# Compressed-attention scores: PSUM bank assignment, accumulation flags, matmul grouping and the Vector reads of the scores

A Trainium2 kernel in Tile, reviewed for correctness before it was run.

## The reference

~~~python
import jax, jax.numpy as jnp
from jax import lax
import numpy as np
D_MODEL = 1024
BATCH = 1
SEQ = 512
DEPTH = 1
D_MIX = D_MODEL
HEAD_DIM = 64
D_RWKV = D_MIX // 2
D_NSA = D_MIX - D_RWKV
RWKV_HEADS = D_RWKV // HEAD_DIM
NSA_Q_HEADS = D_NSA // HEAD_DIM
NSA_KV_HEADS = 2
NSA_GROUP = NSA_Q_HEADS // NSA_KV_HEADS
D_KV = NSA_KV_HEADS * HEAD_DIM
LORA_W = 64
LORA_A = 64
LORA_G = 128
RWKV_SIZES = (D_RWKV, D_RWKV, D_RWKV, LORA_W, LORA_A, LORA_G)
N_RWKV_COLS = sum(RWKV_SIZES)
CMP_BLOCK = 32
CMP_STRIDE = 16
CMP_HIDDEN = 256
SEL_BLOCK = 64
SEL_TOPK = 16
WINDOW = 512
Q_BLOCK = 128
NSA_SIZES = (D_NSA, D_KV, D_KV, D_KV, D_KV, D_KV, D_KV, 3 * NSA_Q_HEADS)
N_NSA_COLS = sum(NSA_SIZES)
N_IN = N_RWKV_COLS + N_NSA_COLS
D_FF = -(-8 * D_MODEL // (3 * 256)) * 256
NORM_EPS = 1e-6
GN_EPS = 64e-5
NEG = -1e30
BIG = 1e30
kernel_name = 'hybrid_rwkv7_nsa_block'
def _split(z, sizes):
    return jnp.split(z, [int(c) for c in np.cumsum(sizes)[:-1]], axis=-1)
def rms_norm(x, g):
    xf = x.astype(jnp.float32)
    y = xf * lax.rsqrt(jnp.mean(xf * xf, axis=-1, keepdims=True) + NORM_EPS)
    return (y * g).astype(x.dtype)
def alibi_slopes(n_heads):
    return 2.0 ** (-8.0 * jnp.arange(1, n_heads + 1, dtype=jnp.float32) / n_heads)
def swiglu(x, w_gate, w_up, w_down):
    return (jax.nn.silu(x @ w_gate) * (x @ w_up)) @ w_down
def rwkv7_time_mix(p, mu, w0, w2, a0, a2, g2, k_k, k_a, r_k, lnx_w, lnx_b):
    B, T, _ = p.shape
    H, N = RWKV_HEADS, HEAD_DIM
    p = p.astype(jnp.float32)
    p_prev = jnp.pad(p, ((0, 0), (1, 0), (0, 0)))[:, :-1]
    p = p + mu * (p_prev - p)
    r, k, v, dw, da, dg = _split(p, RWKV_SIZES)
    w_log = -jax.nn.softplus(-(w0 + jnp.tanh(dw) @ w2)) - 0.5
    decay = jnp.exp(-jnp.exp(w_log))
    a = jax.nn.sigmoid(a0 + da @ a2)
    g = jax.nn.sigmoid(dg) @ g2
    heads = lambda z: z.reshape(B, T, H, N)
    kk = heads(k * k_k)
    kk = kk / jnp.maximum(jnp.sqrt(jnp.sum(kk * kk, axis=-1, keepdims=True)), 1e-12)
    k = k * (1.0 + (a - 1.0) * k_a)
    r, k, v, decay, a = map(heads, (r, k, v, decay, a))
    xs = tuple(jnp.moveaxis(z, 1, 0) for z in (r, decay, k, v, -kk, kk * a))
    def step(S, inp):
        r_t, w_t, k_t, v_t, a_t, b_t = inp
        sa = jnp.einsum('bhvk,bhk->bhv', S, a_t)
        S = S * w_t[:, :, None, :] + sa[..., None] * b_t[:, :, None, :] + v_t[..., None] * k_t[:, :, None, :]
        return S, jnp.einsum('bhvk,bhk->bhv', S, r_t)
    S0 = jnp.zeros((B, H, N, N), jnp.float32)
    _, y = lax.scan(step, S0, xs)
    y = jnp.moveaxis(y, 0, 1)
    mean = jnp.mean(y, axis=-1, keepdims=True)
    var = jnp.mean(jnp.square(y - mean), axis=-1, keepdims=True)
    y = ((y - mean) * lax.rsqrt(var + GN_EPS)).reshape(B, T, D_RWKV) * lnx_w + lnx_b
    bonus = jnp.sum(r * k * r_k, axis=-1, keepdims=True) * v
    return (y + bonus.reshape(B, T, D_RWKV)) * g
def nsa_attention(p, pe_k, pe_v, ck1, ck2, cv1, cv2):
    B, T, _ = p.shape
    Hk, G, dk = NSA_KV_HEADS, NSA_GROUP, HEAD_DIM
    p = p.astype(jnp.float32)
    q, kc, vc, ks, vs, kw, vw, gl = _split(p, NSA_SIZES)
    q = q.reshape(B, T, Hk, G, dk) * (dk ** -0.5)
    gates = jax.nn.sigmoid(gl).reshape(B, T, Hk, G, 3)
    kv_heads = lambda z: z.reshape(B, T, Hk, dk)
    n_cmp = (T - CMP_BLOCK) // CMP_STRIDE + 1
    cmp_idx = np.arange(n_cmp)[:, None] * CMP_STRIDE + np.arange(CMP_BLOCK)[None, :]
    def compress(z, pe, w1, w2):
        blk = kv_heads(z)[:, cmp_idx] + pe[None, None, :, None, :]
        blk = jnp.transpose(blk, (0, 3, 1, 2, 4)).reshape(B, Hk, n_cmp, CMP_BLOCK * dk)
        return jax.nn.gelu(blk @ w1) @ w2
    k_cmp = compress(kc, pe_k, ck1, ck2)
    v_cmp = compress(vc, pe_v, cv1, cv2)
    cmp_start = np.arange(n_cmp) * CMP_STRIDE
    cmp_end = jnp.asarray(cmp_start + CMP_BLOCK - 1)
    n_sel = T // SEL_BLOCK
    top_k = min(SEL_TOPK, n_sel)
    sel_start = np.arange(n_sel) * SEL_BLOCK
    ov = np.clip(np.minimum(cmp_start[:, None] + CMP_BLOCK, sel_start[None, :] + SEL_BLOCK)
                 - np.maximum(cmp_start[:, None], sel_start[None, :]), 0, None) / CMP_STRIDE
    ov = jnp.asarray(ov, jnp.float32)
    k_sel = kv_heads(ks).reshape(B, n_sel, SEL_BLOCK, Hk, dk).transpose(0, 3, 1, 2, 4)
    v_sel = kv_heads(vs).reshape(B, n_sel, SEL_BLOCK, Hk, dk).transpose(0, 3, 1, 2, 4)
    pad = ((0, 0), (WINDOW, 0), (0, 0), (0, 0))
    k_win = jnp.pad(kv_heads(kw), pad)
    v_win = jnp.pad(kv_heads(vw), pad)
    slopes = alibi_slopes(NSA_Q_HEADS).reshape(Hk, G)
    b_ix = jnp.arange(B)[:, None, None, None]
    h_ix = jnp.arange(Hk)[None, :, None, None]
    blk_ids = jnp.arange(n_sel)
    def query_block(qi):
        q0 = qi * Q_BLOCK
        t = q0 + jnp.arange(Q_BLOCK)
        qb = lax.dynamic_slice_in_dim(q, q0, Q_BLOCK, 1)
        gb = lax.dynamic_slice_in_dim(gates, q0, Q_BLOCK, 1)
        s = jnp.einsum('bqhgd,bhcd->bhgqc', qb, k_cmp)
        s = s - slopes[None, :, :, None, None] * jnp.abs(t[:, None] - cmp_end[None, :])
        ok_c = cmp_end[None, :] <= t[:, None]
        p_c = jax.nn.softmax(jnp.where(ok_c, s, NEG), axis=-1) * jnp.any(ok_c, axis=-1)[:, None]
        o_c = jnp.einsum('bhgqc,bhcd->bqhgd', p_c, v_cmp)
        imp = jnp.einsum('bhgqc,cn->bhqn', p_c, ov)
        cur = t // SEL_BLOCK
        valid = blk_ids[None, :] <= cur[:, None]
        forced = (blk_ids[None, :] == 0) | (blk_ids[None, :] == cur[:, None]) | (blk_ids[None, :] == cur[:, None] - 1)
        imp = jnp.where(valid, jnp.where(forced, BIG, imp), NEG)
        top_v, top_i = lax.top_k(imp, top_k)
        kg = k_sel[b_ix, h_ix, top_i]
        vg = v_sel[b_ix, h_ix, top_i]
        pos = top_i[..., None] * SEL_BLOCK + jnp.arange(SEL_BLOCK)
        s = jnp.einsum('bqhgd,bhqnjd->bhgqnj', qb, kg)
        s = s - slopes[None, :, :, None, None, None] * jnp.abs(t[:, None, None] - pos)[:, :, None]
        ok_s = ((top_v > 0.5 * NEG)[..., None] & (pos <= t[:, None, None]))[:, :, None]
        s = jnp.where(ok_s, s, NEG).reshape(B, Hk, G, Q_BLOCK, top_k * SEL_BLOCK)
        p_s = jax.nn.softmax(s, axis=-1)
        o_s = jnp.einsum('bhgqm,bhqmd->bqhgd', p_s, vg.reshape(B, Hk, Q_BLOCK, top_k * SEL_BLOCK, dk))
        kwb = lax.dynamic_slice_in_dim(k_win, q0, Q_BLOCK + WINDOW, 1)
        vwb = lax.dynamic_slice_in_dim(v_win, q0, Q_BLOCK + WINDOW, 1)
        pos_w = q0 - WINDOW + jnp.arange(Q_BLOCK + WINDOW)
        dist = t[:, None] - pos_w[None, :]
        s = jnp.einsum('bqhgd,bkhd->bhgqk', qb, kwb) - slopes[None, :, :, None, None] * jnp.abs(dist)
        ok_w = (pos_w[None, :] >= 0) & (dist >= 0) & (dist < WINDOW)
        p_w = jax.nn.softmax(jnp.where(ok_w, s, NEG), axis=-1)
        o_w = jnp.einsum('bhgqk,bkhd->bqhgd', p_w, vwb)
        return gb[..., 0:1] * o_c + gb[..., 1:2] * o_s + gb[..., 2:3] * o_w
    out = lax.map(query_block, jnp.arange(T // Q_BLOCK))
    return jnp.moveaxis(out, 0, 1).reshape(B, T, D_NSA)
def setup_inputs(seed: int = 0) -> dict:
    key = jax.random.key(seed)
    ks = jax.random.split(key, 26)
    f32 = jnp.float32
    L = DEPTH
    def nrm(k, shape, scale):
        return jax.random.normal(k, shape, f32) * scale
    def gain(k, shape):
        return 1.0 + 0.02 * jax.random.normal(k, shape, f32)
    return {
        'x': nrm(ks[0], (BATCH, SEQ, D_MODEL), 1.0),
        'norm1_g': gain(ks[1], (L, D_MODEL)),
        'w_in': nrm(ks[2], (L, D_MODEL, N_IN), D_MODEL ** -0.5),
        'mu_shift': jax.random.uniform(ks[3], (L, N_RWKV_COLS), f32),
        'rwkv_w0': jax.random.uniform(ks[4], (L, D_RWKV), f32, -4.0, 1.0),
        'rwkv_w2': nrm(ks[5], (L, LORA_W, D_RWKV), 0.1),
        'rwkv_a0': nrm(ks[6], (L, D_RWKV), 0.5),
        'rwkv_a2': nrm(ks[7], (L, LORA_A, D_RWKV), 0.1),
        'rwkv_g2': nrm(ks[8], (L, LORA_G, D_RWKV), LORA_G ** -0.5),
        'rwkv_k_k': 0.85 + 0.05 * jax.random.normal(ks[9], (L, D_RWKV), f32),
        'rwkv_k_a': gain(ks[10], (L, D_RWKV)),
        'rwkv_r_k': nrm(ks[11], (L, RWKV_HEADS, HEAD_DIM), 0.1),
        'rwkv_lnx_w': gain(ks[12], (L, D_RWKV)),
        'rwkv_lnx_b': nrm(ks[13], (L, D_RWKV), 0.01),
        'nsa_pe_k': nrm(ks[14], (L, CMP_BLOCK, HEAD_DIM), 0.1),
        'nsa_pe_v': nrm(ks[15], (L, CMP_BLOCK, HEAD_DIM), 0.1),
        'nsa_cmp_k_w1': nrm(ks[16], (L, CMP_BLOCK * HEAD_DIM, CMP_HIDDEN), (CMP_BLOCK * HEAD_DIM) ** -0.5),
        'nsa_cmp_k_w2': nrm(ks[17], (L, CMP_HIDDEN, HEAD_DIM), CMP_HIDDEN ** -0.5),
        'nsa_cmp_v_w1': nrm(ks[18], (L, CMP_BLOCK * HEAD_DIM, CMP_HIDDEN), (CMP_BLOCK * HEAD_DIM) ** -0.5),
        'nsa_cmp_v_w2': nrm(ks[19], (L, CMP_HIDDEN, HEAD_DIM), CMP_HIDDEN ** -0.5),
        'w_out': nrm(ks[20], (L, D_MIX, D_MODEL), D_MIX ** -0.5),
        'norm2_g': gain(ks[21], (L, D_MODEL)),
        'ffn_w_gate': nrm(ks[22], (L, D_MODEL, D_FF), D_MODEL ** -0.5),
        'ffn_w_up': nrm(ks[23], (L, D_MODEL, D_FF), D_MODEL ** -0.5),
        'ffn_w_down': nrm(ks[24], (L, D_FF, D_MODEL), D_FF ** -0.5),
        'norm_f_g': gain(ks[25], (D_MODEL,)),
    }
def reference(x, norm1_g, w_in, mu_shift, rwkv_w0, rwkv_w2, rwkv_a0, rwkv_a2, rwkv_g2,
              rwkv_k_k, rwkv_k_a, rwkv_r_k, rwkv_lnx_w, rwkv_lnx_b, nsa_pe_k, nsa_pe_v,
              nsa_cmp_k_w1, nsa_cmp_k_w2, nsa_cmp_v_w1, nsa_cmp_v_w2, w_out, norm2_g,
              ffn_w_gate, ffn_w_up, ffn_w_down, norm_f_g):
    h = x
    for i in range(DEPTH):
        u = rms_norm(h, norm1_g[i])
        p_rwkv, p_nsa = jnp.split(u @ w_in[i], [N_RWKV_COLS], axis=-1)
        y_rwkv = rwkv7_time_mix(p_rwkv, mu_shift[i], rwkv_w0[i], rwkv_w2[i], rwkv_a0[i], rwkv_a2[i],
                                rwkv_g2[i], rwkv_k_k[i], rwkv_k_a[i], rwkv_r_k[i],
                                rwkv_lnx_w[i], rwkv_lnx_b[i])
        y_nsa = nsa_attention(p_nsa, nsa_pe_k[i], nsa_pe_v[i], nsa_cmp_k_w1[i], nsa_cmp_k_w2[i],
                              nsa_cmp_v_w1[i], nsa_cmp_v_w2[i])
        y = jnp.concatenate([y_rwkv, y_nsa], axis=-1).astype(h.dtype)
        h = h + y @ w_out[i]
        h = h + swiglu(rms_norm(h, norm2_g[i]), ffn_w_gate[i], ffn_w_up[i], ffn_w_down[i])
    return rms_norm(h, norm_f_g)
_drawn_inputs = setup_inputs
def setup_inputs(seed=0):
    import zlib
    import numpy as np
    out = dict(_drawn_inputs(seed))
    spreads = {}
    factors = {'norm1_g': 3.184,
     'rwkv_k_k': 47.744,
     'rwkv_k_a': 6.244,
     'rwkv_lnx_w': 57.168,
     'rwkv_lnx_b': 200.0,
     'nsa_pe_k': 94.792,
     'norm2_g': 13.542,
     'norm_f_g': 21.96,
     'nsa_pe_v': 41.833}
    for name, (base, spread) in spreads.items():
        noise = np.random.default_rng([zlib.crc32(name.encode()), seed]).standard_normal(out[name].shape)
        drawn = base * np.exp(spread * noise) if base else spread * noise
        out[name] = __import__('jax').numpy.asarray(drawn.astype(out[name].dtype))
    for name, factor in factors.items():
        out[name] = (out[name] * factor).astype(out[name].dtype)
    return out
~~~

## The kernel before

This version failed with a data race:

~~~text
PsumBankConflict: PSUM bank conflict (core 0): PE WRITE(b63_449) and the earlier PE WRITE(b63_449) both use PSUM bank 6, partitions 0-31, and nothing orders them: the earlier instruction is PE instruction #864 and engine PE is only synchronized with PE instructions through #825. PSUM collision: two Tensor Engine matmuls from different row tiles (stationary operands at SBUF partitions 0 and 64, tiling mode 64x128) write the same PSUM bank quadrant (partitions 0-127 and 0-127) without ordering. The PE array runs different row tiles of one tiling mode concurrently; on trn2 this is NRT error 1004 (PSUM_COLLISION) at 4 or more fp32 columns per matmul and silently wrong sums at 1-2 columns. Order the two with a semaphore wait, or put them on different banks. (neuron-cc's scheduler fences such pairs, in a pass concourse does not run; Tile serializes the accesses to each PSUM bank.)
Prior Instruction I-3127 :  PE Matmult wait:S[DVE_49]>=303 out=[dt.float32@b63_449_set:[[512, 128], [1, 64]]] in=[dt.float32r@KC_128_set:[[128, 64], [1, 64]], dt.float32r@QH0_316_set+128:[[512, 64], [1, 128]]] start_tensor_calc=True stop_tensor_calc=False tile_size=(64, 128) tile_position=(0, 0) 
Current Instruction I-3128 :  PE Matmult out=[dt.float32@b63_449_set+256:[[512, 128], [1, 64]]] in=[dt.float32r@KC_128_set+8256:[[128, 64], [1, 64]], dt.float32r@QH0_316_set+32896:[[512, 64], [1, 128]]] start_tensor_calc=False stop_tensor_calc=False tile_size=(64, 128) tile_position=(64, 0) 
~~~

Parts that the change does not touch are left out, as marked.

~~~python
import math
from contextlib import ExitStack
import numpy as np
import heapq
import sys
import concourse.bass as bass
import concourse.tile as tile
from concourse import mybir
from concourse._compat import with_exitstack
F32 = mybir.dt.float32
F32R = mybir.dt.float32r
AF = mybir.ActivationFunctionType
OP = mybir.AluOpType
AX = mybir.AxisListType
GROUP = 880
THR = 3400.0
ANY = {'s2': 24, 's16': 3, 'at': 8, 'mm': 3, 's4': 3}
PORT = 1.0
OFFS = 0.0
SWITCH = 48.0
PACE = 0.8
LAGD = 0.0
COLD = 0.0
ENG = ("PE", "ACT", "DVE", "POOL", "SP")
TABLE = {"Sqrt": 1, "Silu": 2, "Exp": 3, "Tanh": 3}
LAT_OUT = {"PE": 197, "ACT": 145, "DVE": 128, "POOL": 90, "SP": 920}
# ... lines 27 to 43 left out
class Rec:
    def __init__(self, nc):
# ... lines 46 to 51 left out
        self.sync = Proxy(self, "SP", nc.sync)
        self.glue = False
        self.claim = None
        self.look = {}
# ... lines 56 to 60 left out
    def cost(self, eng, m, a, k):
# ... lines 62 to 67 left out
        if eng == "PE":
# ... lines 69 to 72 left out
            K, M = l.ap[0][1], free_n(l)
# ... lines 74 to 106 left out
    def form(self, m, a):
        w = a[1]
        K, M = w.ap[0][1], (w.ap[0][1] if m == "transpose" else free_n(w))
# ... lines 110 to 135 left out
    def add(self, eng, m, f, a, k):
# ... lines 137 to 139 left out
        if eng == "PE":
# ... lines 141 to 146 left out
            else:
                inc = c
            if last is not None and last.eng == "PE" and (self.glue or last.out == a[0].tensor.name and last.gc + inc + old - c < GROUP):
                o = last
                w = o.cols * o.rowf
# ... lines 152 to 214 left out
    def deps(self, o, a, k):
# ... lines 216 to 218 left out
        if self.claim is not None:
            name = self.claim.tensor.name
            T = self.t.setdefault(name, dict(t=self.claim.tensor, acc=[], first=o.i, n=0, ops=set()))
            T["ops"].add(o.i)
            if name not in o.tiles: o.tiles.append(name)
        for wr, aps in ((False, ins), (True, outs)):
            for ap in aps:
# ... lines 226 to 231 left out
                T = self.t[name]
# ... lines 233 to 245 left out
    def schedule(self):
# ... lines 247 to 298 left out
        TICK = 10240 / 3
# ... lines 300 to 417 left out
P = 128
T = 512
D = 1024
KD = D // P
DFF = 2816
NF = DFF // P
NH = 8
HD = 64
NHP = 4
C = 64
NC = T // C
NEPS = 1e-6
GEPS = 64e-5
NEG = -1e30
V_G1, V_G2 = 0, 8
V_MU = 16
V_W0, V_A0, V_KK, V_KA, V_RK, V_LW, V_LB = 30, 34, 38, 42, 46, 50, 54
V_PEK, V_PEV = 58, 74
NV = 90
C_ID = 0
C_BO = 128
C_CEN = 256
C_MSK = 384
C_ONE = 512
C_BASE = 640
C_CB = 1152
C_ANY = 1280
C_QSC = 1281
C_NSL = 1285
C_SL = 1293
C_SEL = 1301
C_E = 1333
C_LOW = 1461
NCONST = 1462
NLATE = 4
NPRE = 2
NSEV = 9
PBAT = (2, 3)
QORDER = (1, 3, 2, 0)
POOL_LO = True
POOL_SC = False
N_X = 16
N_S2 = 47
N_S4 = 5
N_SV = 3
N_RAW = 3
N_SPL = 4
SOLVE_STEP = 4
def PLAN(sol, comp):
    S_, C_ = [sol], [comp]
    return [S_, S_, S_, S_, S_ + C_, S_, S_, S_, C_, C_, C_, C_, C_, C_, C_, C_, [], []]
BIAS = {
# ... lines 470 to 502 left out
LOOK = {'head_spread': 300, 'norm_a': 300, 'out_w': 60, 'proj_plain': 300, 'parted': 130, 'blocks': 200, 'out_mm': 300, 'group_norm': 60, 'compress': 200, 'att_v': 130, 'keys_split': 300, 'shifted': 60, 'head_sums': 200, 'proj_tok': 130, 'chain': 60, 'solve': 60, 'added': 200, 'finish': 200}
def make_consts():
# ... lines 505 to 519 left out
    for qt in range(4):
        tt = p[:, None] + qt * P
        c[:, C_CB + 32 * qt:C_CB + 32 * qt + 32] = np.where(
            (e[None, :] <= tt) & (np.arange(32)[None, :] < 31), e[None, :] - tt, NEG)
    c[:, C_ANY] = p >= 31
    for g in range(4):
        h = np.where(p < HD, g, 4 + g)
        c[:, C_QSC + g] = 0.125 * 2.0 ** (h + 1)
    for h in range(NH):
        c[:, C_NSL + h] = -(2.0 ** -(h + 1))
        c[:, C_SL + h] = 2.0 ** -(h + 1)
# ... lines 531 to 537 left out
def block_kernel(ctx, tc, xT, xtok, wfm, wtm, vecs, lora, g2w, w1k, w1v, w2k, w2v,
                 wout, wg, wu, wd, gfb, consts, out, dbg=None):
    nc = Rec(tc.nc)
    V, S, G, PE, SY = nc.vector, nc.scalar, nc.gpsimd, nc.tensor, nc.sync
    def mm(o, l, r, start=True, stop=True, glue=False):
        nc.glue = glue
        PE.matmul(o, l, r, start=start, stop=stop)
        nc.glue = False
    def mm3(o, ahi, alo, bhi, blo, first, last):
        mm(o, ahi, bhi, start=first, stop=False)
# ... lines 548 to 566 left out
    def show(name, ap):
        if dbg is not None and name in dbg:
            SY.dma_start(dbg[name], ap)
    def rows(par):
        return slice(par * HD, (par + 1) * HD)
    cp = ctx.enter_context(tc.tile_pool(name="cp", bufs=1))
    wp = ctx.enter_context(tc.tile_pool(name="wp", bufs=1))
    ps = ctx.enter_context(tc.tile_pool(name="ps", bufs=2, space=bass.MemoryType.PSUM))
    ds_ = ctx.enter_context(tc.tile_pool(name="ds", bufs=1, space=bass.MemoryType.DRAM))
    rk = ctx.enter_context(tc.tile_pool(name="rk", bufs=1, side="right"))
    tp = ctx.enter_context(tc.tile_pool(name="tp", bufs=1))
    cst = cp.tile([P, NCONST], F32, name="cst")
    vec = cp.tile([P, NV], F32, name="vec")
    ident = cst[:, C_ID:C_ID + P]
    nscr = ds_.tile([2, C, NHP, NC, C], F32, name="nscr")
    tscr = ds_.tile([2, P, 32, 32], F32, name="tscr")
    def vcol(i):
        return vec[:, i:i + 1]
    def s2(name, shape=(T,), dt=F32):
        return tp.tile([P] + list(shape), dt, name=name, tag="s2", bufs=N_S2)
    def sx(name, shape=(T,), dt=F32):
        return tp.tile([P] + list(shape), dt, name=name, tag="s2", bufs=N_S2)
    def s4(name, shape, dt=F32):
        return tp.tile([P] + list(shape), dt, name=name, tag="s4", bufs=N_S4)
    nbank = [0]
    def bank(tag, bufs):
        nbank[0] += 1
        return ps.tile([P, 512], F32, name=f"b{nbank[0]}", tag=tag, bufs=bufs)
    def bmm():
        return bank("mm", 2)
    def brw():
        return bank("rw", 3)
    def bat():
        return bank("at", 2)
    def load_raw(src, n, name):
        raw = tp.tile([P, n], F32, name=f"{name}w", tag="s2", bufs=N_S2)
        SY.dma_start(raw, src)
        return raw
    def split(raw, n, name, pool=None):
        if pool is None:
            hi = tp.tile([P, n], F32R, name=f"{name}h", tag="s2", bufs=N_S2)
            lo = tp.tile([P, n], F32R, name=f"{name}l", tag="s2", bufs=N_S2)
# ... lines 609 to 622 left out
    raw1 = [load_raw(wfm[1, :, k * 512:k * 512 + 512], 512, f"wf1{k}") for k in range(2)]
    SY.dma_start(cst[:, 0:C_BASE], consts[:, 0:C_BASE])
    rt = cp.tile([P, 4], F32, name="rt")
    epst = cp.tile([P, 4], F32, name="epst")
# ... lines 627 to 639 left out
    nc.first = len(nc.ops)
    SY.dma_start(cst[:, C_BASE:NCONST], consts[:, C_BASE:NCONST])
    for k in range(KD):
        xr = xrs[k]
# ... lines 644 to 649 left out
    hrt = cp.tile([P, 4], F32, name="hrt")
    omu = cp.tile([P, 14], F32, name="omu")
    hv = cp.tile([P, 16], F32, name="hv")
# ... lines 653 to 659 left out
    R = s2("R")
    def stats():
        b = brw()
        for t in range(4):
            mm(b[:, t:t + 1], acc[:, t * P:(t + 1) * P], cst[:, C_ONE:C_ONE + 1])
        S.activation(rt, b[:, 0:4], AF.Sqrt, bias=epst[:, 0:1], scale=1.0 / D)
        V.reciprocal(rt, rt)
# ... lines 667 to 670 left out
        rb = brw()
        mm(rb, cst[:, C_ONE:C_ONE + P], dgr)
        copy(R, rb)
    plan = []
# ... lines 675 to 677 left out
    def proj(i):
        o = bat() if i in PBAT else bmm()
        for half in range(2):
            if i == 0:
# ... lines 682 to 686 left out
            for j in range(4):
                k = half * 4 + j
                sl = slice(j * P, (j + 1) * P)
                mm3(o, hi[:, sl], lo[:, sl], xhi[k], xlo[k], k == 0, k == KD - 1)
            tick()
# ... lines 692 to 702 left out
    AR = rk.tile([P, NHP, NC, 2, C], F32, name="AR", tag="s16", bufs=4)
    NMQ = [rk.tile([P, NHP, NC, 2 * C], F32, name=f"NMQ{i}", tag="s16", bufs=4) for i in range(2)]
    bk = rk.tile([P, NHP, NC, 2, C], F32, name="bk", tag="s16", bufs=4)
    DC = cp.tile([P, NHP, NC], F32, name="DC")
    msk4 = cst[:, C_MSK:C_MSK + 2 * C].unsqueeze(1).broadcast_to([P, 4, 2 * C])
    er = cp.tile([P, P], F32R, name="er")
    lor = s2("lor")
# ... lines 710 to 713 left out
    def head_sums(srcs, name, scale, bias, floor):
        b = brw()
        for hp in range(NHP):
            mm(b[hp * 32:(hp + 1) * 32, :], cst[:, C_SEL:C_SEL + 32], srcs[hp], glue=hp > 0)
        inv = s2(name)
        S.activation(inv, b, AF.Sqrt, bias=bias, scale=scale)
# ... lines 720 to 723 left out
    def parted(v, name):
        vh = s2(f"{name}h", dt=F32R)
        vs = s2(f"{name}s", dt=F32R)
        copy(vh, v)
        V.scalar_tensor_tensor(vs, vh, cst[:, C_LOW:C_LOW + 1], v, op0=OP.mult, op1=OP.subtract)
        return vs
    def head_spread(o, hp, part):
        r = slice(hp * 32, (hp + 1) * 32)
        mm(o, er[r, :], part[r, :])
    def keys_norm():
        V.tensor_copy(er, cst[:, C_E:C_E + P])
        sqs = []
        for hp in range(NHP):
# ... lines 737 to 740 left out
    def lora_split(pwa):
        res = []
        for z in range(2):
            r, ro = rows(z), rows(1 - z)
            w_ = s2(f"lw{z}", dt=F32R)
            copy(w_[r], lor[r])
# ... lines 747 to 755 left out
    def prep_a(hp, kinv, pwa):
        hs = slice(hp * P, (hp + 1) * P)
        o = brw()
        oa = brw()
        for z, (w_, x_) in enumerate(pwa):
            for y in range(2):
                mm((o, oa)[z], w_[:, hs], x_[y], start=y == 0, stop=y == 1, glue=z + y > 0)
        pa = s4(f"pa{hp}", (2, T))
        pb = s4(f"pb{hp}", (2, T))
# ... lines 765 to 791 left out
        for par in range(2):
            r = rows(par)
            V.scalar_tensor_tensor(bk[r, hp, :, par, :], chunks(ta)[r], -0.5, w[r], op0=OP.mult, op1=OP.mult)
            times(bk[r, hp, :, 1 - par, :], chunks(kf)[r], w[r])
        dec[hp] = D1
    def prep_b(hp):
# ... lines 798 to 801 left out
        for c4 in range(2):
            os_ = [brw(), brw()]
            for j in range(4):
                c = c4 * 4 + j
                for par in range(2):
                    r = rows(par)
                    mm(os_[par][:, j * P:(j + 1) * P], bk[r, hp, c, :, :].rearrange("p a t -> p (a t)"),
                       AR[r, hp, c, :, :].rearrange("p a t -> p (a t)"), glue=j % 2 > 0 or par > 0)
            for par in range(2):
                V.tensor_tensor(NMQ[par][:, hp, c4 * 4:c4 * 4 + 4, :], os_[par].rearrange("p (u t) -> p u t", t=P), msk4,
                                op=OP.mult)
        for par in range(2):
            SY.dma_start(nscr[par, :, hp], NMQ[par][rows(par), hp, :, 0:C])
        selr = tp.tile([P, 32], F32, name=f"sr{hp}", tag="sr", bufs=4)
        scaled(selr, cst[:, C_SEL:C_SEL + 32], vcol(V_RK + hp))
        for par in range(2):
            r = rows(par)
            times(q3[r], AR[r, hp, :, 1, :], bk[r, hp, :, 1 - par, :])
        sel[hp] = selr
        if hp == NHP - 1:
            o = brw()
            for z in range(NHP):
                mm(o[z * 32:(z + 1) * 32, :], sel[z], pr[z], glue=z > 0)
            copy(bsum, o)
    def solve():
        NS = s4("NS", (32, 32))
        TS = s4("TS", (32, 32))
        TM = s4("TM", (32, 32))
        for par in range(2):
            for b in range(2):
                d0 = (par * 2 + b) * 32
                bs = slice(b * 32, b * 32 + 32)
                SY.dma_start(NS[d0:d0 + 32, :, :], nscr[par, bs, :, :, bs].rearrange("s h c t -> (h c) s t"))
        G.memset(TS, 0.0)
        G.memset(TS.rearrange("p a b -> p (a b)")[:, 0:1024:33], 1.0)
        yield
        for s in range(31):
            n = 31 - s
            a = NS[:, s, s + 1:32].unsqueeze(2).broadcast_to([P, n, s + 1])
            b = TS[:, s:s + 1, 0:s + 1].broadcast_to([P, n, s + 1])
            V.tensor_tensor(TM[:, 0:n, 0:s + 1], a, b, op=OP.mult)
            V.tensor_tensor(TS[:, s + 1:32, 0:s + 1], TS[:, s + 1:32, 0:s + 1], TM[:, 0:n, 0:s + 1], op=OP.add)
            if s % SOLVE_STEP == SOLVE_STEP - 1:
                yield
        TT = TM
# ... lines 847 to 886 left out
    def supply(c):
        if c % 2 == 0:
            o = brw()
            ov = o.rearrange("p (h a v) -> p h a v", a=2, v=HD)
            for hp in range(NHP):
                mm(o[:, hp * P:(hp + 1) * P], pv[hp][:, c * C:(c + 2) * C], cst[:, C_CEN:C_CEN + P])
            for z in range(2):
                svs[c + z] = rk.tile([P, 2, NHP, HD], F32, name=f"SV{c + z}", tag="SV", bufs=N_SV)
                copy(svs[c + z][HD:P, 0], ov[rows(z), :, 0, :])
                copy(svs[c + z][0:HD, 1], ov[rows(z), :, 1, :])
        SV = svs.pop(c)
        BK = None
        if c < NC - 1:
            BK = rk.tile([P, NHP, 2, C], F32, name=f"BK{c}", tag="BK", bufs=2)
# ... lines 901 to 904 left out
        o = brw()
        ov = o[:, 0:256].rearrange("p (h v) -> p h v", v=HD)
        for hp in range(NHP):
            for par in range(2):
                r = rows(1 - par)
                mm(ov[r, hp, :], NMQ[par][r, hp, c, 0:C], SV[r, par, hp, :])
        for par in range(2):
            r = rows(1 - par)
            copy(NMQ[par][r, :, c, 0:C], ov[r])
        feed[c] = (SV, BK)
    def chain():
        Sst = None
        supply(0)
        for c in range(NC):
            SV, BK = feed.pop(c)
            U = rk.tile([P, NHP, HD], F32, name=f"U{c}", tag="U", bufs=2)
            if Sst is not None:
                o = brw()
                ov = o[:, 0:256].rearrange("p (h v) -> p h v", v=HD)
                for hp in range(NHP):
                    for par in range(2):
                        mm(ov[rows(1 - par), hp, :], AR[rows(par), hp, c, 0, :], Sst[rows(par), hp, :])
                for par in range(2):
                    ro = rows(1 - par)
                    V.tensor_tensor(U[rows(par)], ov[ro], NMQ[par][ro, :, c, 0:C], op=OP.add)
            else:
                for par in range(2):
                    copy(U[rows(par)], NMQ[par][rows(1 - par), :, c, 0:C])
            yield
            o2 = brw()
            o2v = o2[:, 0:256].rearrange("p (h v) -> p h v", v=HD)
            for hp in range(NHP):
                for par in range(2):
                    r = rows(par)
                    mm(o2v[r, hp, :], NMQ[par][r, hp, c, 0:C], U[r, hp, :])
            copy(SV[0:HD, 0], o2v[0:HD])
# ... lines 941 to 944 left out
            if c < NC - 1:
                o3 = brw()
                o3v = o3[:, 0:256].rearrange("p (h v) -> p h v", v=HD)
                for hp in range(NHP):
                    for par in range(2):
                        mm(o3v[rows(par), hp, :], BK[:, hp, par, :], SV[:, par, hp, :])
                Sn = rk.tile([P, NHP, HD], F32, name=f"S{c}", tag="S", bufs=2)
                dcb = DC[:, :, c:c + 1].broadcast_to([P, NHP, HD])
                if Sst is None:
                    V.tensor_tensor(Sn, o3v, dcb, op=OP.mult)
# ... lines 955 to 959 left out
            for hp in range(NHP):
                for par in range(2):
                    mm(o4v[rows(par), hp, :], SV[:, par, hp, :], NMQ[par][:, hp, c, C:2 * C], start=hp == 0, stop=Sst is None and hp == NHP - 1)
            if Sst is not None:
                for hp in range(NHP):
                    for par in range(2):
                        r = rows(par)
                        mm(o4v[r, hp, :], Sst[r, hp, :], AR[r, hp, c, 1, :], start=False, stop=hp == NHP - 1)
            copy(AR[:, :, c, 1, :], o4v)
# ... lines 969 to 972 left out
    def group_norm():
        YT = AR[:, :, :, 1, :]
        show("YT", YT)
        Y2 = rk.tile([P, 2, 4, T], F32R, name="Y2", tag="s16", bufs=4)
        gs = rk.tile([P, 2, 4, T], F32, name="gs", tag="s16", bufs=4)
# ... lines 978 to 987 left out
        for hp in range(NHP):
# ... lines 989 to 993 left out
            o = brw()
            head_spread(o, hp, bs)
            V.tensor_tensor(pv[hp], o, pv[hp], op=OP.mult)
            plus(y, y, pv[hp])
            og = brw()
            sl = slice(hp * P, (hp + 1) * P)
            mm3(og, g2p[0][:, sl], g2p[1][:, sl], sgp[0], sgp[1], True, True)
            V.tensor_tensor(y, y, og, op=OP.mult)
            yhi[hp], ylo[hp] = Y2[:, 0, hp, :], Y2[:, 1, hp, :]
            copy(yhi[hp], y)
            minus(ylo[hp], y, yhi[hp])
            show(f"y{hp}", y)
            yield
    NT = 280
    QH, QL = {}, {}
    kn, zc, KH, KL = {}, {}, {}, {}
    VT = [s2(f"VT{j}", (2, 256)) for j in range(2)]
    gt = cp.tile([P, 4, NH, 3], F32, name="gt")
    KC = cp.tile([P, 2, 2, 32], F32R, name="KC")
    vc = {}
    def proj_q(g):
        o = proj(14 + g)
        qf = s2(f"qf{g}")
        V.scalar_tensor_tensor(qf, o, cst[:, C_QSC + g:C_QSC + g + 1], R, op0=OP.mult, op1=OP.mult)
        QH[g], QL[g] = s2(f"QH{g}", dt=F32R), s2(f"QL{g}", dt=F32R)
        copy(QH[g], qf)
        minus(QL[g], qf, QH[g])
    def proj_plain(i, name, d, key):
        o = proj(i)
        d[key] = s2(name)
        V.tensor_tensor(d[key], o, R, op=OP.mult)
    def proj_tok():
        ots = [bmm(), bmm(), bat(), bat()]
        for k in range(KD):
            hi, lo = weights(wtm[:, k * NT:(k + 1) * NT], NT, f"wt{k}")
            for t in range(4):
                ts_ = slice(t * P, (t + 1) * P)
                mm3(ots[t][:, 0:NT], xhi[k][:, ts_], xlo[k][:, ts_], hi, lo, k == 0, k == KD - 1)
            if k % 2:
                tick()
        for t in range(4):
            o = ots[t]
            S.activation(VT[t // 2][:, t % 2, :], o[:, 0:256], AF.Copy, scale=rt[:, t:t + 1])
            S.activation(gt[:, t].rearrange("p h b -> p (h b)"), o[:, 256:NT], AF.Tanh, scale=hrt[:, t:t + 1])
        gf = gt.rearrange("p t h b -> p (t h b)")
        affine(gf, gf, 0.5, 0.5)
    def keys_split(br):
        KH[br], KL[br] = sx(f"kh{br}", dt=F32R), sx(f"kl{br}", dt=F32R)
        copy(KH[br], kn[br])
        minus(KL[br], kn[br], KH[br])
    def blocks(z, pe):
        blk = s4(f"blk{z}", (16, 2, 32))
        G.memset(blk[:, :, :, 31], 0.0)
        for kv in range(2):
            zr = zc[z][rows(kv)].rearrange("p (c j) -> p j c", j=16)
            for jp in range(2):
                for half in range(2):
                    S.activation(blk[rows(jp), 8 * half:8 * half + 8, kv, 0:31], zr[:, jp::2, half:half + 31], AF.Copy)
            plus(blk[:, :, kv, 0:31], blk[:, :, kv, 0:31],
                            vec[:, pe:pe + 16].unsqueeze(2).broadcast_to([P, 16, 31]))
        return blk
    def compress():
        blks = [blocks(0, V_PEK), blocks(1, V_PEV)]
        hb = bat()
        yield
        for q in range(8):
            ws = [load_raw(src[:, 2 * q:2 * q + 2, :].rearrange("p j n -> p (j n)"), 512, f"w1{z}{q}")
                  for z, src in ((0, w1k), (1, w1v))]
            for j in range(2):
                jj = 2 * q + j
                for z in range(2):
                    mm(hb[rows(z), 0:256], blks[z][:, jj, :, :].rearrange("p k c -> p (k c)"),
                       ws[z][:, j * 256:j * 256 + 256], start=jj == 0, stop=jj == 15)
            yield
        hx = small("pchx", 3, (256,))
        ht = small("pcht", 3, (256,))
        V.tensor_copy(hx, hb[:, 0:256])
        times(ht, hx, hx)
        affine(ht, ht, 0.044715, 1.0)
        times(ht, ht, hx)
        S.activation(ht, ht, AF.Tanh, scale=math.sqrt(2.0 / math.pi))
        V.scalar_tensor_tensor(hx, ht, 1.0, hx, op0=OP.add, op1=OP.mult)
        o = bat()
        for j in range(2):
            PE.transpose(o[:, j * P:(j + 1) * P], hx[:, j * P:(j + 1) * P], ident)
        hT = small("pchT", 3, (2, P))
        S.activation(hT.rearrange("p j c -> p (j c)"), o[:, 0:256], AF.Copy, scale=0.5)
        hV = blks[0].rearrange("p a b c -> p (a b c)")[:, 0:512].rearrange("p (a b c d) -> p a b c d", a=2, b=2, c=4)
        for j in range(2):
            S.activation(hV[:, j], hT[:, j, 64:P].rearrange("p (k c) -> p k c", c=32).unsqueeze(2)
                         .broadcast_to([P, 2, 4, 32]), AF.Copy)
        wv = cp.tile([P, 2, P + HD], F32, name="wv")
        SY.dma_start(wv[:, :, 0:P], w2k)
        SY.dma_start(wv[:, :, P:P + HD], w2v)
        o = bat()
        for j in range(2):
            mm(o[:, 0:64], wv[:, j, 0:P], hT[:, j, 0:64], start=j == 0, stop=j == 1)
        kcf = small("pckcf", 3, (64,))
        V.tensor_copy(kcf, o[:, 0:64])
        kcv = kcf.rearrange("p (k c) -> p k c", c=32)
        V.tensor_copy(KC[:, :, 0, :], kcv)
        V.tensor_tensor(KC[:, :, 1, :], kcv, KC[:, :, 0, :], op=OP.subtract)
        VC = s2("VC", (2, 4, HD))
        G.memset(VC, 0.0)
        o = bat()
        for kv in range(2):
            for j in range(2):
                mm(o[:, kv * HD:(kv + 1) * HD], hV[:, j, kv].rearrange("p r c -> p (r c)"), wv[:, j, P:P + HD],
                   start=j == 0, stop=j == 1)
        for g in range(4):
            r = slice(g * 32, (g + 1) * 32)
            V.tensor_copy(VC[r, :, g, :], o[r, 0:P].rearrange("p (k d) -> p k d", d=HD))
        vc[0] = VC
    slb = cst[:, C_SL:C_SL + NH].unsqueeze(2).broadcast_to([P, NH, 32])
    ob, pct, ph = {}, {}, {}
    on = [sx(f"on{g}") for g in range(4)]
    def small(name, bufs, shape=(NH,)):
        return tp.tile([P] + list(shape), F32, name=name, tag=name[:2], bufs=bufs)
    def att_cmp(qt):
        qs = slice(qt * P, (qt + 1) * P)
        o = bat()
        for g in range(4):
            for z in range(2):
                for kv in range(2):
                    r, c = rows(kv), (kv * 4 + g) * 64
                    mm(o[:, c:c + (32 if z else 64)], (QH, QL)[z][g][r, qs],
                       KC[r, kv, 0, :] if z else KC[r, kv].rearrange("p a c -> p (a c)"),
                       start=g + z + kv == 0, stop=g == 3 and z + kv == 2)
        pc = small(f"pc{qt}", 3, (NH, 32))
        sc = small(f"sc{qt}", 2)
        ov = o.rearrange("p (h a c) -> p h a c", a=2, c=32)
        V.tensor_tensor(pc, ov[:, :, 0, :],
                        cst[:, C_CB + 32 * qt:C_CB + 32 * qt + 32].unsqueeze(1).broadcast_to([P, NH, 32]), op=OP.add)
        V.tensor_tensor(pc, ov[:, :, 1, :], pc, op=OP.add)
        V.tensor_reduce(sc, pc, axis=AX.X, op=OP.max)
        minus(pc, pc, sc.unsqueeze(2).broadcast_to([P, NH, 32]))
        times(pc, pc, slb)
        S.activation(pc, pc, AF.Exp)
        V.tensor_reduce(sc, pc, axis=AX.X, op=OP.add)
        V.reciprocal(sc, sc)
        V.tensor_tensor(sc, sc, gt[:, qt, :, 0], op=OP.mult)
        if qt == 0:
            V.tensor_scalar(sc, sc, cst[:, C_ANY:C_ANY + 1], None, op0=OP.mult)
        times(pc, pc, sc.unsqueeze(2).broadcast_to([P, NH, 32]))
        pct[qt] = pc
    def att_cmp_t(qt):
        o = bat()
        for kv in range(2):
            PE.transpose(o[:, kv * P:(kv + 1) * P], pct[qt][:, kv * 4:kv * 4 + 4, :].rearrange("p h c -> p (h c)"), ident)
        pt = small(f"pt{qt}", 1, (256,))
        copy(pt, o[:, 0:256])
        pct[qt] = pt
    def att_s(qt, br):
        n = qt + 1
        qs = slice(qt * P, (qt + 1) * P)
        mx = small(f"mx{qt}{br}", 3)
        sm = small(f"sm{qt}{br}", 3)
        if qt >= 2 and br == 0:
            pb = rk.tile([P, 2, 4, T], F32, name=f"pb{qt}{br}", tag="s16", bufs=4)
            pt = [[pb[:, kv, g, 0:n * P] for g in range(4)] for kv in range(2)]
        elif qt >= 2:
            pq = [[s4(f"p{qt}{br}{kv}{i}", (2, T)) for i in range(2)] for kv in range(2)]
            pt = [[pq[kv][g // 2][:, g % 2, 0:n * P] for g in range(4)] for kv in range(2)]
        elif qt == 1:
            pq = [s4(f"p{qt}{br}{kv}", (4, 256)) for kv in range(2)]
            pt = [[pq[kv][:, g, :] for g in range(4)] for kv in range(2)]
        else:
            pq = s4(f"p{qt}{br}", (2, 4, P))
            pt = [[pq[:, kv, g, :] for g in range(4)] for kv in range(2)]
        ph[qt, br] = pt
        for g in range(4):
            os_ = [bmm(), bmm()]
            for z, (q_, k_) in enumerate(((QH, KH), (QL, KH), (QH, KL))):
                for kv in range(2):
                    r = rows(kv)
                    mm(os_[kv][:, 0:n * P], q_[g][r, qs], k_[br][r, 0:n * P], start=z == 0, stop=z == 2, glue=z + kv > 0)
            for kv in range(2):
                h = kv * 4 + g
                V.tensor_tensor_reduce(pt[kv][g], os_[kv][:, 0:n * P], cst[:, C_BASE + (4 - n) * P:C_BASE + T], 1.0, 2 * NEG,
                                       op0=OP.add, op1=OP.max, accum_out=mx[:, h:h + 1])
            if g % 2:
                yield
        V.tensor_tensor(mx, mx, cst[:, C_NSL:C_NSL + NH], op=OP.mult)
        for h in range(NH):
            S.activation(pt[h // 4][h % 4], pt[h // 4][h % 4], AF.Exp, bias=mx[:, h:h + 1], scale=2.0 ** -(h + 1),
                         accum_out=sm[:, h:h + 1])
        V.reciprocal(sm, sm)
        V.tensor_tensor(sm, sm, gt[:, qt, :, 1 + br], op=OP.mult)
        for h in range(NH):
            scaled(pt[h // 4][h % 4], pt[h // 4][h % 4], sm[:, h:h + 1])
    def att_v(qt, br):
        n = qt + 1
        pt = ph.pop((qt, br))
        if br == 0:
            ob[qt] = bank("ot", 1)
        for k in range(n):
            pts = []
            for kv in range(2):
                o = bat()
                for g in range(4):
                    PE.transpose(o[:, g * P:(g + 1) * P], pt[kv][g][:, k * P:(k + 1) * P], ident)
                pT = sx(f"pT{qt}{br}{k}{kv}")
                copy(pT, o)
                pts.append(pT)
            for kv in range(2):
                mm(ob[qt][rows(kv), :], VT[k // 2][:, k % 2, br * P + kv * HD:br * P + (kv + 1) * HD], pts[kv],
                   start=br == 0 and k == 0, stop=False, glue=kv == 1)
            yield
        if br == 1:
            for g in range(4):
                for kv in range(2):
                    mm(ob[qt][rows(kv), g * P:(g + 1) * P], vc[0][:, kv, g, :], pct[qt][:, kv * P:(kv + 1) * P],
                       start=False, stop=g == 3)
            for g in range(4):
                copy(on[g][:, qt * P:(qt + 1) * P], ob[qt][:, g * P:(g + 1) * P])
    def drain(*gens):
        gens = list(gens)
        while gens:
            for g in list(gens):
                if next(g, StopIteration) is StopIteration:
                    gens.remove(g)
    SY.dma_start(lor, lora)
    SY.dma_start(g2s, g2w)
    o0 = proj(0)
    stats()
    pk[0] = shifted(0, "pk0", o0)
    for hp in range(1, NHP):
        pk[hp] = shifted(hp, f"pk{hp}")
    pwa = shifted(4, "pwa")
    S.activation(pwa[0:HD, :], pwa[0:HD, :], AF.Tanh)
    pwa = lora_split(pwa)
    kinv = keys_norm()
    wst = s2("wst", (NC, C))
    G.memset(wst, 0.0)
    pdg = shifted(5, "pdg")
    S.activation(sg, pdg, AF.Tanh, scale=0.5)
    affine(sg, sg, 0.5, 0.5)
    for hp in range(NHP):
        prep_a(hp, kinv, pwa)
        pr[hp] = shifted(6 + 2 * hp, f"pr{hp}")
        if hp:
            prep_b(hp - 1)
        pv[hp] = shifted(7 + 2 * hp, f"pv{hp}")
    proj_q(0)
    prep_b(NHP - 1)
    sv = solve()
    next(sv)
    T1 = None
    def sol():
        nonlocal T1
        T1 = next(sv, T1) or T1
    cg = compress()
    def comp():
        next(cg, None)
# ... lines 1248 to 1289 left out
    Yn = rk.tile([P, 2, 4, T], F32R, name="Yn", tag="s16", bufs=4)
    for g in range(4):
        yhi[4 + g], ylo[4 + g] = Yn[:, 0, g, :], Yn[:, 1, g, :]
        copy(yhi[4 + g], on[g])
        minus(ylo[4 + g], on[g], yhi[4 + g])
    hb_ = [[bmm(), brw()], [bmm(), brw()], [bat(), brw()], [bat(), bank("ot", 1)]]
    wo = {}
    def out_mm(k, t, half):
        ts_ = slice(t * P, (t + 1) * P)
        hi, lo = wo[k, half]
        mm3(hb_[t][half], yhi[k][:, ts_], ylo[k][:, ts_], hi, lo, k == 0, k == 7)
# ... lines 1301 to 1314 left out
    ms2 = cp.tile([P, 4, 2], F32, name="ms2")
    ub = rk.tile([P, 2, 2, 4, 256], F32, name="ub", tag="s16", bufs=4)
    scrs = []
    def norm_a(t):
        scr = [s2(f"scr{t}{half}") for half in range(2)]
        for half in range(2):
            hs = slice(half * 512, half * 512 + 512)
            V.tensor_tensor(h[t][:, hs], hb_[t][half], h[t][:, hs], op=OP.add)
            S.activation(scr[half], h[t][:, hs], AF.Square, accum_out=ms2[:, t, half:half + 1])
        r = ms2[:, t, 0:1]
        V.tensor_tensor(r, r, ms2[:, t, 1:2], op=OP.add)
# ... lines 1326 to 1330 left out
    def norm_b(t, banks):
        ts_ = slice(t * P, (t + 1) * P)
        for k4 in range(2):
            o = banks[k4]
# ... lines 1335 to 1358 left out
    NP = NF // 2
# ... lines 1360 to 1370 left out
    def xtile(name):
        return rk.tile([P, 2, 2, 4, 256], F32R, name=name, tag="s16", bufs=4)
    wf, wraw = {}, {}
    WNAMES = ("wg", "wu")
# ... lines 1375 to 1418 left out
    def product(p, nm, x):
        o = fb()
        for z in range(2):
            hi, lo = wf.pop((p, z, nm))
            for j in range(4):
                sl = slice(j * P, (j + 1) * P)
                cs = slice(z * 256, z * 256 + 256)
                f, l = j == 0 and z == 0, j == 3 and z == 1
                xh, xl = xf[x][j]
# ... lines 1428 to 1431 left out
    def part(name, tag, bufs):
        return rk.tile([P, 512], F32, name=name, tag=tag, bufs=bufs)
# ... lines 1434 to 1436 left out
    def gated(p, i, l, c):
        f = 2 * p + i
        if araw[f] is None:
            if 2 * NPRE <= f < 2 * NPRE + 8:
                if f == 2 * NPRE:
                    big[0] = rk.tile([P, 8, T], F32, name="acts", tag="s16", bufs=4)
# ... lines 1443 to 1448 left out
    FORMS = dict(p1=("a11", "b11"), p2=("a12", "b21"), p3=("s4", "b22"), p4=("a22", "t4"),
# ... lines 1450 to 1510 left out
    ms3 = cp.tile([P, 4, 3], F32, name="ms3")
    rs3 = cp.tile([P, 4], F32, name="rs3")
    S.activation(rs3, last[:, 0:4], AF.Sqrt, bias=epst[:, 0:1], scale=0.0)
    def added(o, t, half):
        hs = h[t][:, half * 512:half * 512 + 512]
        V.tensor_tensor(hs, o, hs, op=OP.add)
        sq = s2(f"fs{half}{t}")
        S.activation(sq, hs, AF.Square, accum_out=ms3[:, t, half:half + 1])
        if half == 0 or t == 3:
            V.tensor_tensor(hs, hs, gfs[half], op=OP.mult)
    def finish(t):
        r = rs3[:, t:t + 1]
# ... lines 1523 to 1533 left out
    ring = rk.tile([P, 8, T], F32R, name="ring", tag="s16", bufs=4)
# ... lines 1535 to 1557 left out
    def into(os, a, b, first, last):
        for t in range(2):
            ts_ = slice(t * P, (t + 1) * P)
            mm3(os[t], a[0][:, ts_], a[1][:, ts_], b[0], b[1], first, last)
    def half_of(a, i):
        return [z[:, i * 256:i * 256 + 256] for z in a]
    mid = rk.tile([P, 8, T], F32, name="mid", tag="s16", bufs=4)
    ms = {}
    cact = rk.tile([P, 2, 4, T], F32R, name="cact", tag="s16", bufs=4)
# ... lines 1567 to 1593 left out
    def onto(t, half, c):
        hs = h[t][:, half * 512:half * 512 + 512]
        later.append(lambda: V.tensor_tensor(hs, c, hs, op=OP.add))
    o7 = [fb() for _ in range(2)]
    for p in range(NSEV):
# ... lines 1599 to 1634 left out
    for t in range(2):
        hs = h[2 + t][:, 0:512]
        V.tensor_tensor(hs, o7[t], hs, op=OP.add)
        added(o7[t], 2 + t, 1)
    for t in range(4):
        for half, o in ((0, o2[t]), (1, o3[t])) if t < 2 else ((0, o4[t - 2]),):
            for f in range(2 * NSEV, NF):
                ts_ = slice(t * P, (t + 1) * P)
                mm3(o, ca[f][0][:, ts_], ca[f][1][:, ts_], cw[f, half][0], cw[f, half][1], False, f == NF - 1)
            added(o, t, half)
# ... lines 1645 to 1653 left out
def pack(a):
# ... lines 1655 to 1681 left out
    r['wtm'] = tiles(w[:, ct])
    def pc(v):
        return v.reshape(-1, P).T
    mu = f['mu_shift'][0]
    pes = [f[k][0].reshape(16, P).T for k in ('nsa_pe_k', 'nsa_pe_v')]
    r['vecs'] = np.concatenate(
        [pc(f['norm1_g'][0]), pc(f['norm2_g'][0]), np.stack([mu[c] for c in mucols], 1)]
        + [pc(f[k][0].reshape(-1)) for k in ('rwkv_w0', 'rwkv_a0', 'rwkv_k_k', 'rwkv_k_a', 'rwkv_r_k',
                                             'rwkv_lnx_w', 'rwkv_lnx_b')] + pes, 1)
    r['lora'] = np.concatenate([f['rwkv_w2'][0], f['rwkv_a2'][0]], 0)
# ... lines 1692 to 1697 left out
    wo = f['w_out'][0]
    rows = [np.arange(hp * P, (hp + 1) * P) for hp in range(4)]
    for g in range(4):
        rows.append(np.concatenate([np.arange(512 + g * 64, 576 + g * 64), np.arange(512 + (4 + g) * 64, 576 + (4 + g) * 64)]))
    r['wout'] = np.stack([wo[q] for q in rows])
    for n, k in (('wg', 'ffn_w_gate'), ('wu', 'ffn_w_up')):
        m = f[k][0].reshape(KD, P, NF, P)
        r[n] = m.transpose(2, 1, 0, 3).reshape(NF, P, D)
    r['wd'] = f['ffn_w_down'][0].reshape(NF, P, 2, 512).transpose(2, 0, 1, 3)
    r['gfb'] = np.broadcast_to(f['norm_f_g'][None, :], (P, D))
    r['consts'] = make_consts()
    return {k: np.ascontiguousarray(v) for k, v in r.items()}
_ORDER = ['xT', 'xtok', 'wfm', 'wtm', 'vecs', 'lora', 'g2w', 'w1k', 'w1v', 'w2k', 'w2v', 'wout', 'wg', 'wu', 'wd',
          'gfb', 'consts']
def kernel(**inputs):
# ... lines 1713 to 1719 left out
    for name in _ORDER:
        a = packed[name]
        arrays[f"in_{name}_dram"] = a
        args.append(nc.dram_tensor(f"in_{name}_dram", a.shape, _mybir.dt.from_np(a.dtype), kind="ExternalInput").ap())
    o = nc.dram_tensor("out_0_dram", (P, 4, D), F32, kind="ExternalOutput").ap()
# ... lines 1725 to 1731 left out
~~~

## The change

`att_cmp` computes the scores of one 128-query tile against the 32 compressed keys, for two KV heads held on partitions 0–63 and 64–127. Each KV head now gets its own PSUM bank, so that a bank receives matmuls from one PE row tile only. The matmuls of one group are glued so that the two row tiles are issued together. The Vector engine then gathers each bank's four heads into its half of `pc`, and the softmax goes on as before.

~~~diff
--- before.py
+++ after.py
@@ -1110,22 +1110,24 @@
     def small(name, bufs, shape=(NH,)):
         return tp.tile([P] + list(shape), F32, name=name, tag=name[:2], bufs=bufs)
     def att_cmp(qt):
         qs = slice(qt * P, (qt + 1) * P)
-        o = bat()
+        os_ = [bat(), bat()]
         for g in range(4):
             for z in range(2):
                 for kv in range(2):
-                    r, c = rows(kv), (kv * 4 + g) * 64
-                    mm(o[:, c:c + (32 if z else 64)], (QH, QL)[z][g][r, qs],
+                    r, c = rows(kv), g * 64
+                    mm(os_[kv][:, c:c + (32 if z else 64)], (QH, QL)[z][g][r, qs],
                        KC[r, kv, 0, :] if z else KC[r, kv].rearrange("p a c -> p (a c)"),
-                       start=g + z + kv == 0, stop=g == 3 and z + kv == 2)
+                       start=g + z == 0, stop=g == 3 and z == 1, glue=z + kv > 0)
         pc = small(f"pc{qt}", 3, (NH, 32))
         sc = small(f"sc{qt}", 2)
-        ov = o.rearrange("p (h a c) -> p h a c", a=2, c=32)
-        V.tensor_tensor(pc, ov[:, :, 0, :],
-                        cst[:, C_CB + 32 * qt:C_CB + 32 * qt + 32].unsqueeze(1).broadcast_to([P, NH, 32]), op=OP.add)
-        V.tensor_tensor(pc, ov[:, :, 1, :], pc, op=OP.add)
+        for kv in range(2):
+            ov = os_[kv][:, 0:256].rearrange("p (h a c) -> p h a c", a=2, c=32)
+            hs = slice(kv * 4, kv * 4 + 4)
+            V.tensor_tensor(pc[:, hs], ov[:, :, 0, :],
+                            cst[:, C_CB + 32 * qt:C_CB + 32 * qt + 32].unsqueeze(1).broadcast_to([P, 4, 32]), op=OP.add)
+            V.tensor_tensor(pc[:, hs], ov[:, :, 1, :], pc[:, hs], op=OP.add)
         V.tensor_reduce(sc, pc, axis=AX.X, op=OP.max)
         minus(pc, pc, sc.unsqueeze(2).broadcast_to([P, NH, 32]))
         times(pc, pc, slb)
         S.activation(pc, pc, AF.Exp)
~~~

## The check

The check is the build for the chip, then a run in the instruction-level simulator with its race detector on. The run must end, and the outputs must be finite and agree with the reference within bounds. The ways it can end:

A. it passes
B. a data race: two accesses to the same memory (SBUF, PSUM or DRAM) that nothing orders, a PSUM bank conflict among them
C. a semaphore race: a wait that different increments can meet, or an increment or clear that is not ordered with a wait and can change what the wait sees
D. deadlock or hang: instructions wait on each other for ever, whether the build finds the cycle, the simulator stops, or the run times out
E. NaN or inf turns up in an output or on the way
F. wrong values: finite, but they differ from the reference by more than the check allows
G. a read of memory that was never written or still holds another tile's data, or an access out of bounds
H. the build refuses the kernel: no space, an operand or instruction that the hardware rules do not allow, or a check of the builder such as low-precision accumulation
I. the chip stops the program with an error

## The review, before the run

**The reported conflict.** Before, row tiles at partitions 0 and 64 (`r = rows(kv)`) both wrote all 128 partitions of one bank. Now the output is `os_[kv]`, from `os_ = [bat(), bat()]`. Each tile is `[P, 512]` F32, exactly 2 KiB, so it fills a bank. Every matmul into `os_[0]` has its operands on partitions 0–63, and every one into `os_[1]` on 64–127. Within a bank a single row tile writes in program order. `prep_b` and `att_s` already have the same shape of one bank per half.

**Other half-array matmuls.** The rest of the PE stream lies beyond the old stopping point, so it was looked at too.
- `supply` and `chain` send row tiles to different output halves: `ov[r]` from `r`, `ov[rows(1 - par)]` from `rows(par)`, `o4v[r]` from `r`. They touch disjoint quadrants.
- `head_spread` uses one 32-row tile per bank.
- `att_v` contracts over 128 partitions.
- No second instance of the old fault is visible.

**Bank reuse.** The next writer of either `at` bank must wait for the Vector reads of `ov`, and those reads wait for that bank's last matmul. This wait also orders a later change of row tile on the same bank.

**Accumulation flags.** `start=g + z == 0` fires once per bank: (g0, z0) for kv 0, and again for kv 1.
- The Trainium skill's PSUM page says such a start clears the written-bits of the whole bank over the quadrants written. The output covers all four quadrants.
- For g = 1..3, z = 0 overwrites 64 fresh columns. z = 1 adds QL·K_hi onto the first 32 of them. Columns `g * 64` never overlap between heads.
- `stop=g == 3 and z == 1` is the last matmul in each bank. `o4v` in `chain` already relies on one start followed by untouched columns.

**Shapes and layout.** Four heads × 64 columns is 256, matching `os_[kv][:, 0:256]` with `a=2, c=32`. The head index is `kv * 4 + g`, and `hs = slice(kv * 4, kv * 4 + 4)` keeps that order. The mask broadcast shrinks to `[P, 4, 32]` to match. Both halves of `pc` are written before the reduction. Each `tensor_tensor` has only one PSUM input, and the in-place add has identical input and output patterns.

**Uninitialised data.** Columns 256–511 of each bank are neither written nor read. Column 31 of each head comes from zeroed blocks (`G.memset(blk[:, :, :, 31], 0.0)`) and is masked by `NEG`.

**Numerics.** The products are QH·K_hi + QL·K_hi + QH·K_lo, the same three as before. Scaling and softmax are untouched. An all-masked row subtracts its own maximum, and `C_ANY` zeroes it for `qt == 0`.

**Slots: the place that deserves the least trust.** `at` has two banks, and `att_cmp` now needs both at once.
- `glue=z + kv > 0` puts the first write of both tiles into one recorded operation, so the recorder should not strand one half. `att_s` does the same with the two `mm` banks.
- `compress` holds `hb` for a long time, but `att_cmp` needs `KC`, which is produced after `hb` is copied out.
- `att_cmp_t` can hold an `at` bank while it waits for the single `pt` slot. The `att_v` that frees that slot can work through the other bank.
- A chain through `ot` also exists: transposes for a later tile could wait on `ob`, which waits on `pct`. Those transposes drain into `s2`, which has 47 slots, and `ANY['at']` seems to limit how far ahead they run.
- No cycle closes in the visible code. The scheduler body and the call order are not shown.

SBUF sizes, tags and the eight-bank total (2 + 3 + 2 + 1) are unchanged.

The remaining risk is code after the old stopping point that the failing run never reached, and slot order under the recorder.

A 0.79, B 0.06, C 0.01, D 0.06, E 0.01, F 0.04, G 0.01, H 0.02, I 0.00

Forecast: A.

## The result

The version passed the check.

## Why

The earlier run names the fault precisely. I-3127 and I-3128 wrote one tile, `b63_449`, from `tile_position=(0, 0)` and `tile_position=(64, 0)`. Both covered partitions 0–127, and nothing ordered them. Their columns were disjoint, with the second starting 256 elements further on, and the conflict was raised all the same. It counts bank and quadrant, not address.

**Row tiles.** After `os_ = [bat(), bat()]`, the operands on `rows(kv)` go only to `os_[kv]`. Each tile is `[P, 512]` F32, which is 2048 bytes and one bank. The eight matmuls of one bank (four values of `g`, two of `z`) therefore come from one row tile and run in program order. The passing run raised no conflict. A slip that kept `os_[0]` for both values of `kv` and changed only the columns would have rebuilt the old pair (not run).

**Flags.** `start=g + z == 0` is true once for each `kv`, so each bank's written-bits are cleared once. For each head, z = 0 then overwrites 64 clear columns, and z = 1 adds QL·K_hi onto the first 32 of them. Had the old `start=g + z + kv == 0` stayed, the second bank would have had no start. By the Trainium skill's PSUM page, its first matmuls would then add wherever an earlier matmul had left the bit set (not run).

**Columns.** `c = g * 64` gives 0, 64, 128 and 192, and the last write ends at 255. The read is `os_[kv][:, 0:256]`. With the old `(kv * 4 + g) * 64`, the second bank would have been written at 256–511 and read at 0–255, which are bytes this tile never wrote (not run).

**Heads.** The read takes a head's index within its bank, and `hs = slice(kv * 4, kv * 4 + 4)` restores the order h = kv·4 + g. `slb`, `gt` and `att_cmp_t` all use that order. Both halves of `pc` are written before `V.tensor_reduce(sc, pc, axis=AX.X, op=OP.max)`. Exchanging the halves would have paired scores with the other group's slopes and values and given finite wrong numbers (not run).

**Slots.** The tag `at` has two banks, and `att_cmp` now holds both. PSUM is full at 2 + 3 + 2 + 1 banks, so a third was not to be had. Of the other holders, `hb` drains through `V.tensor_copy(hx, hb[:, 0:256])`, which needs nothing from `att_cmp`. The transposes in `att_cmp_t` read the `pct` of their own query tile and drain through `copy(pt, o[:, 0:256])`, which for a later tile waits for the single `pt` slot that `att_v` frees; the order of those calls is not shown. `proj_tok` already held both, with `ots = [bmm(), bmm(), bat(), bat()]`. The run ended, so no cycle closed in the schedule that was built.

**Not settled.** No run shows the change without `glue=z + kv > 0`, so whether that grouping was needed is open. The scheduler body is left out, and with it the reason the slot order works. The numerical margin is not shown, only that the bounds were met.

## On a chip

The Trainium skill's PSUM page describes collisions and written-bits per bank and quadrant as measured on trn2, and the new bank assignment and flags follow those rules, so the repair should carry over. No chip run is shown; the run time and the chip's own rounding of the float32r products remain open, and on those two points nothing is shown.

## The review in hindsight

The forecast was right. The deciding step was "Within a bank a single row tile writes in program order", reached by following `rows(kv)` to `os_[kv]` and checking that one tile fills one bank. The review also looked for a second pair of row tiles in `supply`, `chain`, `head_spread` and `att_v`. That mattered, because the earlier run had stopped at its first conflict and said nothing of later code.

The flags and columns were worked through per bank, and that closed two slips that splitting one bank into two can bring.

The treatment of slots reached the right answer but missed one precedent. It compared `att_s`, which uses the `mm` tag, and ended with "No cycle closes in the visible code" at six per cent for a deadlock. `proj_tok` was a closer precedent: its `bat(), bat()` takes both `at` banks at once in the same kernel. It does not prove the later attention order safe, but it shows that taking the whole tag is not new here.

## What to carry to other kernels

When matmuls contract over fewer than 128 partitions, list for each PSUM bank and quadrant which row tiles write it; disjoint columns do not separate them. When one accumulation bank is split into two, recompute per bank the start and stop conditions, the column offsets and the slice that is read back. Then count the banks of the tag, and check that every earlier holder drains without needing the new holder.
